# A change to a kernel

A Trainium2 kernel in raw Bass for eight cores. Each change is traced through the code before it is run; then its result is given, and at the end why.

## The inputs

From the reference program:

~~~python
D_MODEL = 2048
BATCH = 4
SEQ = 2048
DEPTH = 1
DEC_BATCH = 128
DEC_SEQ = 4
PAST_LEN = 16384
PAGE_SIZE = 128
POOL_WINDOWS = (2, 4, 8, 16)
N_POOL_GROUPS = len(POOL_WINDOWS)
D_POOL = D_MODEL // 2
POOL_GROUP = D_POOL // N_POOL_GROUPS
POOL_BUF = max(POOL_WINDOWS) - 1
N_HEADS = 4
HEAD_QK = D_MODEL // (2 * N_HEADS)
HEAD_V = D_MODEL // N_HEADS
MLSTM_CHUNK = 64
D_FF = ((8 * D_MODEL // 3 + 255) // 256) * 256
PLE_DIM = 256
EPS = 1e-6
kernel_name = 'hybrid_pool_mlstm_decoder_step'
def setup_inputs(seed: int = 0) -> dict:
    key = jax.random.key(seed)
    ks = jax.random.split(key, 32)
    def nrm(k, shape, scale=1.0):
        return jax.random.normal(k, shape, jnp.float32) * scale
    H, K, V = N_HEADS, HEAD_QK, HEAD_V
    n_in = D_POOL + 2 * H * K + 2 * H * V + 2 * H + 2 * D_MODEL
    return {
        'x_prompt': nrm(ks[0], (BATCH, SEQ, D_MODEL)),
        'x_sample': nrm(ks[1], (DEC_BATCH, DEC_SEQ, D_MODEL)),
        'p_prompt': nrm(ks[2], (DEPTH, BATCH, SEQ, PLE_DIM)),
        'p_sample': nrm(ks[3], (DEPTH, DEC_BATCH, DEC_SEQ, PLE_DIM)),
        'state_pool': nrm(ks[4], (DEPTH, DEC_BATCH, POOL_BUF, D_POOL)),
        'state_C': nrm(ks[5], (DEPTH, DEC_BATCH, H, K, V), 0.5),
        'state_n': nrm(ks[6], (DEPTH, DEC_BATCH, H, K), 0.5),
        'state_m': nrm(ks[7], (DEPTH, DEC_BATCH, H)),
        'g_pre_mix': 1.0 + nrm(ks[8], (DEPTH, D_MODEL), 0.05),
        'w_in': nrm(ks[9], (DEPTH, D_MODEL, n_in), D_MODEL ** -0.5),
        'b_i': nrm(ks[10], (DEPTH, H), 0.1),
        'b_f': jnp.linspace(3.0, 6.0, H, dtype=jnp.float32)[None, :] + nrm(ks[11], (DEPTH, H), 0.1),
        'w_pool_grp': nrm(ks[12], (DEPTH, N_POOL_GROUPS, POOL_GROUP, POOL_GROUP), POOL_GROUP ** -0.5),
        's_pool': 1.0 + nrm(ks[13], (DEPTH, D_POOL), 0.1),
        'g_head': 1.0 + nrm(ks[14], (DEPTH, H, V), 0.05),
        'w_pa': nrm(ks[15], (DEPTH, D_POOL, D_MODEL), D_POOL ** -0.5),
        'w_pb': nrm(ks[16], (DEPTH, H * V, D_MODEL), (H * V) ** -0.5),
        'w_out': nrm(ks[17], (DEPTH, D_MODEL, D_MODEL), D_MODEL ** -0.5),
        'g_post_mix': 1.0 + nrm(ks[18], (DEPTH, D_MODEL), 0.05),
        'g_pre_ffn': 1.0 + nrm(ks[19], (DEPTH, D_MODEL), 0.05),
        'w_gate': nrm(ks[20], (DEPTH, D_MODEL, D_FF), D_MODEL ** -0.5),
        'w_up': nrm(ks[21], (DEPTH, D_MODEL, D_FF), D_MODEL ** -0.5),
        'w_down': nrm(ks[22], (DEPTH, D_FF, D_MODEL), D_FF ** -0.5),
        'g_post_ffn': 1.0 + nrm(ks[23], (DEPTH, D_MODEL), 0.05),
        'w_ple': nrm(ks[24], (DEPTH, PLE_DIM, D_MODEL), PLE_DIM ** -0.5),
        'w_ple_gate': nrm(ks[25], (DEPTH, D_MODEL, D_MODEL), D_MODEL ** -0.5),
    }
~~~

## The kernel

This version passes the check below. Parts that the changes do not touch are left out, as marked.

~~~python
import concourse.bass as bass
import concourse.mybir as mybir
import contextlib
import numpy as np
from concourse.bass_utils import run_bass_kernel_spmd
F32 = mybir.dt.float32
BF16 = mybir.dt.bfloat16
ALU = mybir.AluOpType
AF = mybir.ActivationFunctionType
AX = mybir.AxisListType
DM = 2048
NPFX = 1024
NM = 1024
NS = 64
T = NM + NS
# ... lines 16 to 19 left out
HALO = 16
SBUF_BYTES = 212800
NCONST = 128 + 128 + 64 + 64 + 17 + 64 + 16 + 8 + 4 + 4 + 48
CH = ((0, 352), (352, 368), (720, 368))
UNIT = 1472
# ... lines 25 to 34 left out
    def up(self, name, *event, by=1):
        self.n[name] = self.n.get(name, 0) + by
        self.value_of[(name, *event)] = self.n[name]
        return self.sem(name), by
    def landed(self, name, *event):
        return self.up(name, *event, by=16)
    def at(self, name, *event):
        return self.sem(name), self.value_of.get((name, *event), 1)
class Arena:
# ... lines 44 to 46 left out
    def view(self, off, shape, dt):
        n = 1
        for s in shape[1:]:
            n *= s
        nb = n * dsize(dt)
        assert off % 4 == 0 and off + nb <= self.nbytes, (off, nb, self.nbytes)
        v = self.big[0:shape[0], off // 4: off // 4 + (nb + 3) // 4]
        if dt != F32:
            v = v.bitcast(dt)[:, 0:n]
        if len(shape) == 3:
            v = v.rearrange("p (a b) -> p a b", a=shape[1])
        elif len(shape) == 4:
            v = v.rearrange("p (a b c) -> p a b c", a=shape[1], b=shape[2])
        return v
class Bump:
    def __init__(self, arena, start, limit):
        self.A, self.p, self.q = arena, start, limit
    def alloc(self, shape, dt):
# ... lines 65 to 67 left out
        v = self.A.view(self.p, shape, dt)
        self.p += (n * dsize(dt) + 31) // 32 * 32
        assert self.p <= self.q, ("SBUF overflow", self.p, self.q)
        return v
class Pace:
    def __init__(self, gen, rate):
        self.gen, self.rate, self.acc = gen, rate, 0.0
    def tick(self):
        self.acc += self.rate
        while self.acc >= 1.0:
            self.acc -= 1.0
            next(self.gen, None)
    def rest(self):
        for _ in self.gen:
            pass
def flat(t):
    return t.rearrange("p a b -> p (a b)")
ORDER_K = ("t0 t1 00 10 t2 20 01 t3 11 21 30 t4 31 40 41 02 12 22 32 t5 42 50 51 52 03 13 t6 23 33 43 53 "
           "60 t7 61 62 gg 63 gg 70 gg 71 gg 72 gg 73").split()
KSEQ = [(int(k[0]), int(k[1])) for k in ORDER_K if k[0] not in "tg"]
KLATE = ((7, 1), (7, 2), (7, 3))
ROWS = [(i * 128, 128) for i in range(16)] + [(2048, 64)]
NEXT_X = {0: 5, 1: 6, 2: 7, 5: 8, 6: 9, 7: 10, 8: 11, 9: 12, 10: 13, 11: 14, 12: 15, 13: 16}
XBUF = [i if i < 5 else (i - 5) % 3 for i in range(17)]
KEY_AT = {1: (0, 0), 3: (1, 2), 5: (2, 4), 6: (3, 5)}
STEPS = [(tt, hp) for tt in range(8) for hp in range(2)]
U_ORDER = (6, 7, 4, 5, 2, 3, 0, 1)
WINDOW = (2, 4, 8, 16)
NYP = 9
NW = 4
GU_SEQ = [(fc, c) for c in range(3) for fc in range(NW)] + [(fc, c) for fc in range(NW, 44) for c in range(3)]
DN_SEQ = [(b, c) for b in range(12) for c in range(3)] + [(b, c) for c in range(3) for b in range(12, 16)]
# ... lines 100 to 105 stand in the diff
for _i in range(4, 12):
    PROJ_EVAC += [("proj_act" if (12 + (_i - 4) * 3 + _t) % 2 == 0 else "proj_dve", 12 + (_i - 4) * 4 + _t) for _t in range(3)]
    PROJ_EVAC += [("proj_dve", 12 + (_i - 4) * 4 + 3)]
U_EVAC = []
MIX_LAST = {}
_n = 0
for _k, _c in enumerate(U_ORDER):
    U_EVAC += [_n, _n + 1, _n + 2]
    _n += 3
    if _c % 2 == 1 and _k >= 3:
        _n += 6
        MIX_LAST[_c // 2 + 1] = _n - 1
class Layout:
    def __init__(L, nc, big, ps):
        def din(name, shape):
            return nc.dram_tensor(name, shape, F32, kind="ExternalInput").ap()
        def dout(name, shape):
            return nc.dram_tensor(name, shape, F32, kind="ExternalOutput").ap()
        L.ps = ps
        L.x = din("x", [NPFX + T, DM])
        L.xT_in = din("xT", [48, 128, 368])
        L.pT_in = din("pT", [3, 128, 736])
        L.posh = din("posh", [1, HALO])
        L.spoolT = din("spoolT", [4, 128, 2 * NSEQ * 20])
        L.sC = din("sC", [NSEQ, 4, 256, 512])
        L.snT = din("snT", [4, 128, 32])
        L.smT = din("smT", [1, 64])
        L.smP = din("smP", [4, NSEQ])
        L.cst = din("cst", [128, NCONST])
        L.ghT_in = din("ghT", [128, 16])
        L.g_head = din("g_head", [1, 2048])
        L.wig_t = din("wig_t", [128, 128])
        L.wk_t = din("wk_t", [4, 128, 4096])
        L.wq_t = din("wq_t", [8, 128, 2048])
        L.wv_t = din("wv_t", [16, 128, 2048])
        L.wo_t = din("wo_t", [4, 128, 8192])
        L.wu_t = din("wu_t", [8, 128, 2048])
        L.wpool_t = din("wpool_t", [128, 2048])
        L.wmg_t = din("wmg_t", [16, 128, 7168])
        L.wout_t = din("wout_t", [16, 128, 2048])
        L.wgu_t = din("wgu_t", [44, 128, 4096])
        L.wdn_t = din("wdn_t", [16, 128, 5632])
        L.wpg_t = din("wpg_t", [16, 128, 2304])
        L.y_out = dout("y", [48, 128, 368])
        L.poolP = dout("poolP", [128, 120])
        L.CP = dout("CP", [4, 256, 512])
        L.nP = dout("nP", [128, 8])
        L.mP = dout("mP", [1, 4])
        L.poolS = dout("poolS", [4, 128, 480])
        L.CS = dout("CS", [NSEQ, 4, 256, 512])
# ... lines 156 to 162 stand in the diff
        o = [0]
        def take(n, p=128):
            o[0] += n
            return L.csb[0:p, o[0] - n:o[0]]
        L.identF, L.tri, L.triS, L.onesS = take(128), take(128), take(64, 64), take(64, 64)
        L.selE, L.selT = take(17, 64), take(64, 16)
        L.gT, L.spT, L.bibc, L.bfbc = take(16), take(8), take(4), take(4)
        L.g1T, L.g2T, L.g3T = take(16), take(16), take(16)
        L.sel = L.selE[:, 0:16]
        L.identB = B.alloc([128, 128], BF16)
        L.onesF = B.alloc([128, 128], F32)
        L.onesB = B.alloc([128, 128], BF16)
        L.ghT = B.alloc([128, 16], F32)
        L.kts = B.alloc([64, 4, 256], BF16)
        L.vts = B.alloc([64, 4, 512], BF16)
        L.mhalf = B.alloc([128, 1], F32)
        L.gst = B.alloc([128, 17, 16], F32)
        L.dmbS = B.alloc([64, 4], F32)
        L.bLS = B.alloc([64, 4], F32)
        L.mxrow = B.alloc([1, 64], F32)
        L.bLrow = B.alloc([1, 64], F32)
        L.mrun = B.alloc([1, 4], F32)
        L.emf = B.alloc([128, 4], F32)
        L.scr = B.alloc([128, 96], F32)
        L.ssz = B.alloc([128, 64], F32)
        L.wg = B.alloc([128, 16, 8], BF16)
        L.nZ = B.alloc([128, 4, 2], F32)
        L.emR = B.alloc([128, 64], F32)
        L.decR = B.alloc([128, 64], F32)
        L.dec_t = B.alloc([4, 64], F32)
        L.wkS = B.alloc([64, 4], F32)
        L.mnew_sm = B.alloc([16, 4], F32)
        L.mprevT = B.alloc([4, 16], F32)
        L.BD = B.alloc([4, 4, 16], F32)
        L.icnt = B.alloc([128, 4, HALO], F32)
        L.hT = B.alloc([128, 16, HALO + T], BF16)
        o_R1 = L.o_R1 = B.p
        L.bmT = B.alloc([128, 16, T], BF16)
        L.HnM = A.view(o_R1 + 1536, [128, 16, 8, 128], BF16)
        o_R3 = B.p
        L.kT = B.alloc([128, 8, T], BF16)
        L.aT = L.kT
        o_R2 = B.p
        L.wo_ = [B.alloc([128, 16, 512], BF16) for _ in range(2)]
        L.wkq = [A.view(o_R2 + i * 8192, [128, 16, 256], BF16) for i in range(4)]
        o_R4 = B.p
        L.qT = B.alloc([128, 2, 2, T], BF16)
        L.vtok = B.alloc([128, 9, 1024], BF16)
        o_R5 = B.p
        o_END = SBUF_BYTES
        xst = [A.view(o_R4 + i * 8192, [128, DM], F32) for i in range(3)]
        xst += [A.view(o_R3 + i * 8192, [128, DM], F32) for i in range(2)]
        L.xbuf = [xst[XBUF[i]] for i in range(17)]
        PB = Bump(A, o_R5, o_END)
        L.hTP = PB.alloc([128, 16, NPFX], BF16)
        L.kP = PB.alloc([128, 8, 1024], BF16)
        L.xbf = [A.view(o_R3 + i * 4096, [128, DM], BF16) for i in range(2)]
        L.xjk = A.view(o_R3 + 8192, [128, DM], BF16)
        L.gbuf = A.view(o_R4 + 24576, [128, 9, 32], F32)
        L.pgst = A.view(o_R4 + 24576 + 1152, [128, 8, 4], F32)
        L.psT = [ps[:, i * 1024:(i + 1) * 1024].bitcast(BF16).rearrange("p (a b) -> p a b", a=16) for i in range(2)]
        LB = Bump(A, o_R5, o_END)
        L.Zst = LB.alloc([128, 2, 1024], F32)
        L.Zbf = LB.alloc([128, 2, 1024], BF16)
        L.nbf = LB.alloc([128, 2, 2], BF16)
        o_samp = LB.p
        L.Cb = [LB.alloc([128, 2, 2, 512], BF16) for _ in range(3)]
        L.qe = [LB.alloc([128, 2, 64], BF16) for _ in range(2)]
        L.qn = [LB.alloc([128, 2, 64], F32) for _ in range(2)]
        L.sgo_s = [LB.alloc([128, 4, 64], F32) for _ in range(2)]
        L.Sp_s = [LB.alloc([64, 64], BF16) for _ in range(2)]
        L.ebR = [LB.alloc([128, 64], F32) for _ in range(2)]
        L.ebD = LB.alloc([64, 64], F32)
        L.wkm = LB.alloc([64, 16], F32)
        L.wkmb = [LB.alloc([64, 16], BF16) for _ in range(2)]
        L.nsT = [LB.alloc([128, 2, 16], F32) for _ in range(2)]
        L.hN = LB.alloc([128, 4, 64], F32)
        L.hQ = LB.alloc([128, 4, 64], F32)
        L.dnR = LB.alloc([128, 64], F32)
        L.rsR = LB.alloc([128, 64], F32)
        o_samp_end = LB.p
        L.so = [LB.alloc([128, 512], F32) for _ in range(2)]
        L.bmb = [LB.alloc([128, 512], BF16) for _ in range(3)]
        L.Sp = [LB.alloc([128, 128], BF16) for _ in range(3)]
        L.kw = [LB.alloc([128, 256], BF16) for _ in range(3)]
        L.gh = LB.alloc([128, 2, 512], F32)
        o_misc_end = LB.p
        L.ring = [A.view(o_END - (i + 1) * 4096, [128, 16, 128], BF16) for i in range(8)]
        L.nfree = (o_END - o_misc_end) // 4096
        L.nring = ((8, (o_END - o_samp_end) // 4096))
        L.nring = (8, min(8, L.nring[1]))
        assert L.nfree >= 1 and L.nring[1] >= 3
        UB = Bump(A, o_R2, o_R5)
        L.zT = [UB.alloc([128, 2, T], BF16) for _ in range(2)]
        L.wpl = UB.alloc([128, 8, 256], BF16)
        L.uT = [UB.alloc([128, 2, HALO + T], F32) for _ in range(2)]
        L.sab = [UB.alloc([128, HALO + NM], F32) for _ in range(2)]
        L.ext = [UB.alloc([128, 2, NSEQ, 20], F32) for _ in range(2)]
        L.exab = [UB.alloc([128, NSEQ, 20], F32) for _ in range(2)]
        L.ppst = UB.alloc([128, 8, 15], F32)
        L.psst = UB.alloc([128, 2, 240], F32)
        L.wur = [L.ring[0]] + [UB.alloc([128, 16, 128], BF16) for _ in range(2)]
# ... lines 265 to 268 left out
        assert a_wo + 32768 <= o_samp_end and a_hi + 4096 <= SBUF_BYTES
        L.wmg = [A.view(o_samp_end, [128, 56, 128], BF16), A.view(a_w1, [128, 56, 128], BF16)]
        L.mgT = A.view(o_R2, [128, 16, T], BF16)
        L.sga = [A.view(a_sg + i * 2048, [128, 512], F32) for i in range(2)]
        L.sgb = [A.view(a_sg + 4096 + i * 2048, [128, 512], F32) for i in range(2)]
        wo_at = [a_wo + i * 4096 for i in range(8)] + [a_hi] + [o_samp_end + i * 4096 for i in range(3)] \
            + [a_w1 + i * 4096 for i in range(3)] + [a_sg]
        L.wot = [A.view(a, [128, 16, 128], BF16) for a in wo_at]
        pr_at = [o_R1 + i * 2 * UNIT for i in range((o_R2 - o_R1) // (2 * UNIT))]
        assert len(pr_at) >= NYP + 8
        def unit(a):
            return A.view(a, [128, 368], F32)
        prs = [A.view(a, [128, 2, 368], F32) for a in pr_at]
        L.acc1, L.acc2, L.sqa, L.sqb = prs[0], prs[1], prs[2], prs[3:5]
        L.yp, L.xp = prs[5:5 + NYP], prs[5 + NYP:8 + NYP]
        L.rs1 = unit(o_samp_end + 12288)
        L.rs2 = [unit(a) for a in (a_w1 + 12288, a_sg + 4096, a_sg + 4096 + UNIT)]
        L.h2T = A.view(o_R1 - 2 * 16 * (HALO + T), [128, 16, T], BF16)
        ac_at = (o_R1 + 2 * 44 * 736, o_R1, o_R1 + 44 * 736)
        assert ac_at[0] + 44 * 704 == a_w1 + 8704
        L.actc = [A.view(ac_at[c], [128, 44, CH[c][1]], BF16) for c in range(3)]
        L.wgu = [A.view(a_wo + i * 8192, [128, 32, 128], BF16) for i in range(NW)]
        a_s = a_w1 + 8704
        L.sil = [unit(a_s + i * UNIT) for i in range(2)]
        L.wkm4 = A.view(a_s + 2 * UNIT, [64, 4, 16], F32)
        a_c3 = a_w1 + 12288 + UNIT
        a_k = a_sg + 4096 + 2 * UNIT
        L.kwm = [A.view(a, [64, 256], BF16) for a in (a_c3 + 4096, a_k, a_k + 512)]
        assert a_c3 + 4096 + 512 <= a_sg + 4096 and a_k + 1024 <= a_wo and a_s + 2 * UNIT + 256 <= a_w1 + 12288
        a_cs = a_wo + 32768
        L.Cs = [A.view(a, [128, 2, 512], F32) for a in (a_cs, a_cs + 4096, a_c3)]
        L.usc = unit(a_cs + 8192)
# ... lines 301 to 321 stand in the diff
        if i < 4:
            return L.wq_t[(pair * 2 + i // 2) * 2 + i % 2]
        return L.wv_t[(pair * 2 + (i - 4) // 4) * 4 + (i - 4) % 4]
    def dram_pair(L, d, c, q):
        return d[c * 16 + 2 * q:c * 16 + 2 * q + 2].rearrange("a p n -> p a n")[:, :, 0:CH[c][1]]
def pe_program(pe, L, S):
    up, at, bank = S.up, S.at, L.bank
    def transposed(i):
        n = ROWS[i][1]
        pe.wait_ge(*at("front_act", "scaled", i))
        if i == 0:
            pe.wait_ge(*at("front_dve", "identB"))
        if i >= 2:
            pe.wait_ge(*at("front_dve", "hT", i - 2))
        for kc in range(16):
            src = L.HnM[:, kc, i, :] if i < 8 else L.xbf[i % 2][0:n, kc * 128:(kc + 1) * 128]
            ins = pe.transpose(L.psT[i % 2][:, kc, 0:n], src, L.identB[0:n, 0:n])
        ins.then_inc(*up("front_pe", "xT", i))
    def key_prefix(tt, q):
        j = KSEQ.index((tt, q))
# ... lines 342 to 345 left out
        for kc in range(16):
# ... lines 347 to 376 left out
    def gates_sample():
# ... lines 378 to 380 left out
        for kc in range(16):
            ins = pe.matmul(gps[0:64, 0:8], L.hT[:, kc, HALO + NM:HALO + T], L.wg[:, kc, :], start=kc == 0, stop=kc == 15)
# ... lines 383 to 405 left out
        for _ in range(4):
# ... lines 407 to 411 left out
    for k in ORDER_K:
        if k[0] == "t":
            transposed(int(k[1]))
        elif k == "gg":
            gg = gg or gates(L.hTP, 0, 0)
            next(gg, None)
        else:
            key_prefix(int(k[0]), int(k[1]))
    for _ in gg:
# ... lines 421 to 439 left out
    def scalars():
        yield from gates(L.hT, HALO, 8)
# ... lines 442 to 445 left out
    next(gg)
    for j in range(24):
        blk, (t0, n) = j // 3, CH[j % 3]
# ... lines 449 to 453 left out
        for kc in range(16):
            ins = pe.matmul(bank(j % 6, n), w[:, kc, :], L.hT[:, kc, HALO + t0:HALO + t0 + n], start=kc == 0, stop=kc == 15)
        ins.then_inc(*up("key_pe", "kT", j))
        next(gg, None)
    for _ in gg:
# ... lines 459 to 461 left out
    def sample_prep(h):
        hp = h % 2
        c0 = HALO + NM
# ... lines 465 to 469 left out
        elif h == 2:
# ... lines 471 to 484 left out
        for dc in range(2):
            pe.transpose(ktr[0:64, dc * 128:(dc + 1) * 128], L.kT[:, h * 2 + dc, NM:T], L.identB)
        for dc in range(2):
            pe.matmul(mb7[0:64, 128:192], L.kT[:, h * 2 + dc, NM:T], L.qT[:, hp, dc, NM:T], start=dc == 0, stop=dc == 1)
        pe.matmul(mb7[:, 192:256], L.onesF[0:64, :], L.ebD, start=True, stop=True).then_inc(*up("sample_pe", h, "prep"))
        yield
    def sample_units(v):
# ... lines 492 to 506 left out
        ins.then_inc(*up("sample_pe", "unit", v))
# ... lines 508 to 534 left out
    def projections(pair, banks, side):
# ... lines 536 to 548 left out
        for i in range(12):
            w = L.ring[i % nr]
            pe.wait_ge(*at("ring%d" % (i % nr), pair, i))
            if i < 4:
                for t0, n in CH:
                    free_bank(j)
                    for kc in range(16):
                        ins = pe.matmul(bank(banks[j % nb], n), w[:, kc, :], L.hT[:, kc, HALO + t0:HALO + t0 + n],
# ... lines 557 to 561 left out
            else:
                h = pair * 2 + (i - 4) // 4
                for t3 in range(3):
                    free_bank(j)
                    b_ = bank(banks[j % nb])
                    for t_ in range(3):
                        tt = t3 * 3 + t_
                        n = 128 if tt < 8 else 64
                        c0 = HALO + tt * 128
# ... lines 571 to 590 left out
    def prompt(pair, side):
# ... lines 592 to 606 left out
        def out_gate(i, k0, k1):
            tt, hp = STEPS[i]
            c0 = HALO + tt * 128
# ... lines 610 to 692 left out
    def mix(g, banks, nu):
        for c in (2 * g, 2 * g + 1):
            for t0, n in CH:
                if g:
                    free_u(nu)
                elif nu >= 4:
# ... lines 699 to 709 left out
    for k, c in enumerate(U_ORDER):
        pe.wait_ge(*at("wu%d" % (k % 3), k))
        for t0 in (0, 368, 736):
# ... lines 713 to 724 left out
    it = 0
    for c in range(16):
        w = L.wmg[c % 2]
        pe.wait_ge(*at("wmg%d" % (c % 2), c))
        for t0, n in ((0, 512), (512, 512), (1024, 64)):
# ... lines 730 to 736 left out
            for kc in range(16):
                ins = pe.matmul(pga, w[:, kc, :], L.hT[:, kc, HALO + t0:HALO + t0 + n], start=kc == 0, stop=kc == 15)
# ... lines 739 to 741 left out
            for kc in range(16):
                ins = pe.matmul(pgb, w[:, 16 + kc, :], L.hT[:, kc, HALO + t0:HALO + t0 + n], start=kc == 0, stop=kc == 15)
# ... lines 744 to 757 left out
    def column_sums(c, which, acc, pb):
        n = CH[c][1]
        pe.wait_ge(*at("out_dve", which, c))
        pe.matmul(bank(pb, n), L.onesF, acc, start=True, stop=True).then_inc(*up("out_pe", which, c))
    def norm1(c, pb):
        column_sums(c, "acc1", L.acc1[:, 0, 0:CH[c][1]], pb)
    def norm2(c, pb):
        column_sums(c, "acc2", L.acc2[:, 0, 0:CH[c][1]], pb)
    for c in range(3):
        t0, n = CH[c]
# ... lines 768 to 798 left out
    for it, (fc, c) in enumerate(GU_SEQ):
        w = L.wgu[fc % NW]
        t0, n = CH[c]
# ... lines 802 to 829 left out
    def norm3(c):
        n = CH[c][1]
        pe.wait_ge(*at("down_dve", "acc", DN_LAST[c]))
        if c == 0:
            pe.wait_ge(*at("state_dve", "C", 63))
        else:
            pe.wait_ge(*at("down_dve", "rs3", c - 1))
        pe.matmul(bank(6, n), L.onesF, L.acc3[c][:, 0:n], start=True, stop=True).then_inc(*up("down_pe", "acc3", c))
    for it, (b, c) in enumerate(DN_SEQ):
# ... lines 839 to 843 left out
        if it >= 6:
            pe.wait_ge(*at("down_act", "f", it - 6))
        for kc in range(44):
            ins = pe.matmul(bank(it % 6, n), L.wdt[b % 4][:, kc, :], L.actc[c][:, kc, :], start=kc == 0, stop=kc == 43)
        ins.then_inc(*up("down_pe", "f", it))
        if b == 12 and c > 0:
            norm3(c - 1)
    for it, (b, c) in enumerate(PL_SEQ):
        t0, n = CH[c]
        bb = (it % 3) * 2
        pg, pp = bank(bb, n), bank(bb + 1, n)
        w = L.wpt[b % 6]
        if c == 0:
            pe.wait_ge(*at("wpt%d" % (b % 6), b))
        if b == 0:
            pe.wait_ge(*at("pT%d" % c))
        if it < 3:
            pe.wait_ge(*at("down_act", "f", 43 + 2 * it))
        else:
            pe.wait_ge(*at("ple_dve", "e", it - 3))
        for k in range(2):
            pe.matmul(pp, w[:, 16 + k, :], L.pTt[c][:, k, 0:n], start=k == 0, stop=k == 1)
# ... lines 866 to 872 stand in the diff
def act_program(act, L, S):
    up, at, landed, bank = S.up, S.at, S.landed, L.bank
    def square_sum(i):
        n = ROWS[i][1]
        act.wait_ge(*at("x%d" % XBUF[i], i))
        if i == 0:
            act.wait_ge(*at("front_dve", "zeros"))
        if i < 8:
            junk, src = L.HnM[:, :, i, :], L.xbuf[i].rearrange("p (a b) -> p a b", a=16)
        else:
            junk, src = L.xjk[0:n, :], L.xbuf[i][0:n, :]
        act.activation(junk, src, AF.Square, accum_out=L.ssz[0:n, i:i + 1]).then_inc(*up("front_act", "ss", i))
    def scaled(i):
        n = ROWS[i][1]
        if i < 8:
            dst, src = L.HnM[:, :, i, :], L.xbuf[i].rearrange("p (a b) -> p a b", a=16)
        else:
            dst, src = L.xbf[i % 2][0:n, :], L.xbuf[i][0:n, :]
# ... lines 891 to 902 left out
        to = lambda a: L.gst[:, s0:s0 + 8, a:a + 4]
# ... lines 904 to 920 left out
        zf, e, sp, dl = (L.scr[0:64, a:a + 4] for a in (54, 58, 62, 74))
        b_ps = bank(7)[0:64, 16:20]
        to = lambda a: L.gst[0:64, 16, a:a + 4]
# ... lines 924 to 927 left out
        act.activation(sp, e, AF.Ln, bias=1.0).then_inc(*up("gate_act", 16, "sp"))
        act.wait_ge(*at("gate_dve", 16, "bLS"))
        act.activation(to(8), b_ps, AF.Exp, scale=-1.0).then_inc(*up("gate_act", 16, "eb"))
# ... lines 931 to 944 left out
        for _ in range(4):
# ... lines 946 to 949 left out
    for k in ORDER_K:
# ... lines 951 to 954 left out
        elif k == "gg":
            gg = gg or gates(0)
            next(gg, None)
    for _ in gg:
# ... lines 959 to 972 left out
    next(gg)
    for j in range(24):
        t0, n = CH[j % 3]
# ... lines 976 to 978 left out
        next(gg, None)
    for _ in gg:
        pass
    def sample_prep(h):
# ... lines 983 to 991 left out
        act.copy(L.kts[:, h, :], ktr[0:64, 0:256]).then_inc(*up("sample_act", h, "kts"))
# ... lines 993 to 1000 left out
        act.activation(L.rsR, L.rsR, AF.Exp, scale=-0.5).then_inc(*up("sample_act", h, "rs"))
# ... lines 1002 to 1009 left out
    def projections(pair, banks, side):
        nb = len(banks)
        j = 0
        for i in range(12):
            if i < 4:
                for t0, n in CH:
                    if j % 2 == 0:
# ... lines 1017 to 1020 left out
                        act.copy(L.qT[:, i // 2, i % 2, t0:t0 + n], bank(banks[j % nb], n)).then_inc(*up("proj_act", pair, j))
# ... lines 1022 to 1024 left out
            else:
                hp, c = (i - 4) // 4, (i - 4) % 4
                cs = slice(hp * 512 + c * 128, hp * 512 + (c + 1) * 128)
                for t3 in range(3):
                    if (12 + (i - 4) * 3 + t3) % 2 == 0:
                        act.wait_ge(*at("proj_pe", pair, j))
                        bv = bank(banks[j % nb], 384).rearrange("p (a b) -> p a b", b=128)
                        if t3 < 2:
                            act.copy(L.vtok[:, t3 * 3:t3 * 3 + 3, cs], bv).then_inc(*up("proj_act", pair, j))
                        else:
                            act.copy(L.vtok[:, 6:8, cs], bv[:, 0:2, :])
                            act.copy(L.vtok[0:64, 8, cs], bv[0:64, 2, :]).then_inc(*up("proj_act", pair, j))
# ... lines 1037 to 1042 left out
    def prompt(pair, side):
        bps = bank(3)[:, 256:512].bitcast(BF16).rearrange("p (a b) -> p a b", b=128)
        act.wait_ge(*at("proj_dve", pair, 43))
        act.copy(flat(L.Zbf), flat(L.Zst)).then_inc(*up("step_act", pair, "Zbf", -1))
# ... lines 1047 to 1051 left out
        def norm_and_state(i):
# ... lines 1053 to 1061 left out
            if tt < 7:
                act.wait_ge(*at("step_dve", pair, "Z", i))
                act.copy(L.Zbf[:, hp, :], L.Zst[:, hp, :]).then_inc(*up("step_act", pair, "Zbf", i))
        def to_features(i):
# ... lines 1066 to 1070 left out
            act.copy(L.bmT[:, h * 4:(h + 1) * 4, tt * 128:(tt + 1) * 128], bps).then_inc(*up("step_act", pair, "bmT", i))
# ... lines 1072 to 1099 left out
    for k, c in enumerate(U_ORDER):
        for t0 in (0, 368, 736):
# ... lines 1102 to 1105 left out
            act.copy(L.uT[(c // 2) % 2][:, c % 2, t0:t0 + 368], bank(ub[nu % 4], 368)).then_inc(*up("pool_act", "bank", nu))
# ... lines 1107 to 1111 left out
    it = 0
    for c in range(16):
        for t0, n in ((0, 512), (512, 512), (1024, 64)):
# ... lines 1115 to 1130 left out
        t0, n = CH[c]
# ... lines 1132 to 1147 left out
    for c in range(3):
        n = CH[c][1]
        for q in range(8):
# ... lines 1151 to 1165 left out
            else:
                if q >= 2:
                    act.wait_ge(*at("out_dve", "acc1", c, q - 1))
                elif c > 0:
# ... lines 1170 to 1173 left out
            act.copy(L.yp[m % NYP][:, :, 0:n], pv).then_inc(*up("out_act", "y", m))
    for it, (fc, c) in enumerate(GU_SEQ):
        n = CH[c][1]
        if it == 1:
            rsqrt(L.rs1[:, 0:CH[2][1]], "rs1", 2)
            rsqrt(L.rs2[1][:, 0:CH[1][1]], "rs2", 1)
        if it == 8:
            rsqrt(L.rs2[2][:, 0:CH[2][1]], "rs2", 2)
        s_ = L.sil[it % 2][:, 0:n]
        act.wait_ge(*at("gu_dve", "gate", it))
        act.activation(s_, s_, AF.Silu).then_inc(*up("gu_act", it))
        if 1 <= it < 8:
            residual(2, it - 1)
            if it == 7:
                residual(2, 7)
    def rsqrt3(c):
        dst = L.rs3[:, 0:CH[c][1]]
        act.wait_ge(*at("down_dve", "rs3", c))
        act.activation(dst, dst, AF.Ln).then_inc(*up("down_act", "ln", c))
# ... lines 1193 to 1201 stand in the diff
        act.wait_ge(*at("down_pe", "f", it))
        if it == 0:
            act.wait_ge(*at("gu_dve", "act", 131))
            for k in range(3):
                act.wait_ge(*at("Cs%d" % k, "out", 63 - (63 - k) % 3))
        if b == 0:
            act.activation(L.acc3[c][:, 0:n], pb, AF.Square).then_inc(*up("down_act", "sq", it))
        else:
# ... lines 1210 to 1221 stand in the diff
            if b >= 12:
                for k in DN_POST[b - 12]:
                    features(c - 1, k)
    todo = iter(range(16))
    for it, (b, c) in enumerate(PL_SEQ):
        n = CH[c][1]
# ... lines 1228 to 1233 stand in the diff
        if 2 <= it < 12:
            for _ in range(PL_POST[it - 2]):
                features(2, next(todo))
def dve_program(dve, L, S):
    up, at, bank = S.up, S.at, L.bank
    dve.memset(L.onesF, 1.0).then_inc(*up("front_dve", "onesF"))
    dve.memset(L.mhalf, -0.5).then_inc(*up("front_dve", "mhalf"))
    dve.memset(L.onesB, 1.0).then_inc(*up("front_dve", "onesB"))
    dve.memset(L.mrun, 0.0).then_inc(*up("gate_dve", "mrun", -1))
    dve.memset(L.ssz, 0.0).then_inc(*up("front_dve", "ssz"))
    dve.memset(flat(L.gst), 0.0).then_inc(*up("front_dve", "zeros"))
    dve.wait_ge(*at("cst"))
    dve.tensor_copy(L.identB, L.identF).then_inc(*up("front_dve", "identB"))
    def transposed(i):
        n = ROWS[i][1]
        if i < 8:
            dst = L.hTP[:, :, i * 128:(i + 1) * 128]
        else:
            dst = L.hT[:, :, HALO + (i - 8) * 128:HALO + (i - 8) * 128 + n]
# ... lines 1253 to 1255 left out
    def key_prefix(tt, q, scaled):
        j = KSEQ.index((tt, q))
# ... lines 1258 to 1302 left out
        zf, sp, lf, ig, dl = (L.scr[0:64, a:a + 4] for a in (54, 62, 66, 70, 74))
# ... lines 1304 to 1356 left out
    for k in ORDER_K:
        if k[0] == "t":
            transposed(int(k[1]))
        elif k == "gg":
            gg = gg or gates(0)
            next(gg, None)
# ... lines 1363 to 1370 left out
        else:
            tq = (int(k[0]), int(k[1]))
            assert scaled == (tq in KLATE)
            key_prefix(*tq, scaled)
    for _ in gg:
# ... lines 1376 to 1383 left out
    dve.tensor_copy(L.hT[:, :, 0:HALO], L.hTP[:, :, NPFX - HALO:NPFX]).then_inc(*up("front_dve", "halo"))
# ... lines 1385 to 1401 left out
    next(gg)
    for j in range(24):
        t0, n = CH[j % 3]
# ... lines 1405 to 1408 left out
        next(gg, None)
    for _ in gg:
# ... lines 1411 to 1413 left out
    def sample_prep(h):
# ... lines 1415 to 1429 left out
        dve.tensor_tensor(q4(L.qe[hp]), q4(L.qT[:, hp, :, NM:T]), em4, ALU.mult).then_inc(*up("sample_dve", h, "qe"))
# ... lines 1431 to 1439 left out
    def sample_fin(h):
# ... lines 1441 to 1464 left out
        dve.tensor_tensor(L.bmT[:, h * 4:(h + 1) * 4, NM:T], L.hN, L.rsR.unsqueeze(1).broadcast_to([128, 4, 64]), ALU.mult).then_inc(
# ... lines 1466 to 1582 left out
    def window_means(k, c):
# ... lines 1584 to 1589 left out
        dve.tensor_copy(e[:, j, :, 15:19], u[:, HALO + NM:HALO + T].rearrange("p (s j) -> p s j", j=4)).then_inc(
            *up("pool_dve", "ext", c))
        cur, step, bi = u[:, 0:HALO + NM], 1, 0
        while step < w:
# ... lines 1594 to 1596 left out
            dve.tensor_tensor(nxt[:, step:], cur[:, step:], cur[:, 0:HALO + NM - step], ALU.add).then_inc(
# ... lines 1598 to 1601 left out
        dve.tensor_tensor(hd[:, 0:HALO], cur[:, HALO:2 * HALO], L.icnt[:, g, :], ALU.mult).then_inc(*up("pool_dve", "head", c))
# ... lines 1603 to 1605 left out
        dve.tensor_tensor(z[:, 0:HALO], hd[:, 0:HALO], u[:, HALO:2 * HALO], ALU.subtract)
        dve.scalar_tensor_tensor(z[:, HALO:NM], cur[:, 2 * HALO:], 1.0 / w, u[:, 2 * HALO:HALO + NM], ALU.mult, ALU.subtract).then_inc(
# ... lines 1608 to 1617 left out
        dve.scalar_tensor_tensor(z[:, NM:T].rearrange("p (s j) -> p s j", j=4), cur[:, :, 15:19], 1.0 / w, e[:, j, :, 15:19],
                                 ALU.mult, ALU.subtract).then_inc(*up("pool_dve", "z", c))
    side.rate = 0.6
    for k, c in enumerate(U_ORDER):
        for _ in range(3):
# ... lines 1623 to 1625 left out
    it = 0
    for c in range(16):
        for t0, n in ((0, 512), (512, 512), (1024, 64)):
# ... lines 1629 to 1655 left out
    def fold(which, acc, c):
        n = CH[c][1]
        dve.wait_ge(*at("out_dve", which, c, 7))
        dve.tensor_tensor(acc[:, 0, 0:n], acc[:, 0, 0:n], acc[:, 1, 0:n], ALU.add).then_inc(*up("out_dve", which, c))
    def mean_eps(dst, which, sums, c, pb):
        n = CH[c][1]
        dve.wait_ge(*at("out_pe", sums, c))
        dve.tensor_scalar(dst[:, 0:n], bank(pb, n), 1.0 / DM, EPS, ALU.mult, ALU.add).then_inc(*up("out_dve", which, c))
# ... lines 1664 to 1677 left out
    for c in range(3):
        for q in range(8):
# ... lines 1680 to 1699 left out
            elif q >= 1:
# ... lines 1701 to 1724 left out
    for it, (fc, c) in enumerate(GU_SEQ):
# ... lines 1726 to 1738 left out
        if it in (0, 4, 8):
# ... lines 1740 to 1751 left out
            dve.wait_ge(*at("out_act", "h2T", 2, 7))
        dve.tensor_tensor(L.actc[c][:, fc, :], s_, u_, ALU.mult).then_inc(*up("gu_dve", "act", it))
        if 1 <= it < 8:
            residual(2, it - 1)
            if it >= 3:
                add2(2, it - 2)
            if it == 7:
                residual(2, 7)
                add2(2, 6)
                add2(2, 7)
                fold("acc2", L.acc2, 2)
        if it >= 12:
            side.tick()
    side.rest()
    def mean_eps3(c):
        n = CH[c][1]
        dve.wait_ge(*at("down_pe", "acc3", c))
        if c > 0:
            dve.wait_ge(*at("down_dve", "f", c - 1, 15))
# ... lines 1771 to 1781 stand in the diff
        dve.wait_ge(*at("down_dve", "f", c, b))
        dve.tensor_tensor(x_, x_, f_, ALU.add).then_inc(*up("down_dve", "x2", c, b))
    for it, (b, c) in enumerate(DN_SEQ):
        n = CH[c][1]
        if b > 0:
            a3 = L.acc3[c][:, 0:n]
            dve.wait_ge(*at("down_act", "sq", it))
            if b == 1:
                dve.wait_ge(*at("down_act", "sq", DN_SEQ.index((0, c))))
            else:
                dve.wait_ge(*at("down_dve", "acc", DN_SEQ.index((b - 1, c))))
            dve.tensor_tensor(a3, a3, L.sq3[it % 2][:, 0:n], ALU.add).then_inc(*up("down_dve", "acc", it))
        if c > 0:
            if b == 12:
                mean_eps3(c - 1)
            if b >= 12:
                for k in DN_POST[b - 12]:
                    residual3(c - 1, k)
    todo = iter(range(16))
    for it, (b, c) in enumerate(PL_SEQ):
# ... lines 1802 to 1804 left out
        if 2 <= it < 12:
            for _ in range(PL_POST[it - 2]):
                residual3(2, next(todo))
        s_, y_ = L.sg[it % 4][:, 0:n], L.yb[it % 6][:, 0:n]
# ... lines 1809 to 1813 left out
        dve.wait_ge(*at("down_dve", "x2", c, b))
        dve.tensor_tensor(y_, s_, L.x2c[c][:, b, :], ALU.add).then_inc(*up("ple_dve", "y", it))
def pool_program(pool, L, S):
    up, at, landed, bank = S.up, S.at, S.landed, L.bank
# ... lines 1818 to 1846 left out
    def state_load(v):
        h, s2 = v // 8, v % 8
        if v >= 3:
            pool.wait_ge(*at("sample_pe", "unit", v - 3))
# ... lines 1851 to 1853 left out
    def samples(pair):
        for h in (pair * 2, pair * 2 + 1):
# ... lines 1856 to 1858 left out
            sg = L.sgo_s[h % 2]
            pool.tensor_tensor(sg, sg, L.ghT[:, h * 4:h * 4 + 4].unsqueeze(2).broadcast_to([128, 4, 64]), ALU.mult).then_inc(
# ... lines 1861 to 1940 left out
    for k, c in enumerate(U_ORDER):
        g, j = c // 2, c % 2
        for _ in range(3):
# ... lines 1944 to 1948 left out
        pool.tensor_copy(L.ppst[:, c, :], L.uT[g % 2][:, j, HALO + NM - 15:HALO + NM]).then_inc(*up("pool_pool", "ppst", c))
# ... lines 1950 to 1987 left out
    for it, (fc, c) in enumerate(GU_SEQ):
# ... lines 1989 to 1994 left out
    for b in range(1, 4):
        pool.wait_ge(*at("gu_pe", 1, GU_SEQ.index((40 + b, 2))))
# ... lines 1997 to 2001 left out
    for it, (b, c) in enumerate(DN_SEQ):
# ... lines 2003 to 2012 left out
    for it, (b, c) in enumerate(PL_SEQ):
# ... lines 2014 to 2016 left out
def sp_program(sp, L, S):
    at, landed = S.at, S.landed
    def x_load(i):
        r0, n = ROWS[i]
        sp.dma_start(out=L.xbuf[i][0:n, :], in_=L.x[r0:r0 + n, :]).then_inc(*landed("x%d" % XBUF[i], i))
    x_load(0)
    sp.dma_start(out=L.csb, in_=L.cst).then_inc(*landed("cst"))
    for i in range(1, 5):
        x_load(i)
    sp.dma_start(out=L.ghT, in_=L.ghT_in).then_inc(*landed("ghT"))
# ... lines 2027 to 2029 left out
    sp.dma_start(out=L.emR, in_=L.smT.partition_broadcast(128).rearrange("p a b -> p (a b)")).then_inc(*landed("emR"))
    sp.dma_start(out=L.mprevT, in_=L.smP).then_inc(*landed("mprev"))
    sp.wait_ge(*at("gate_dve", 16, "mnew"))
    sp.dma_start(out=L.mS, in_=L.dec_t[:, 32:48]).then_inc(*landed("out"))
    sp.wait_ge(*at("gate_dve", "mrun", 15))
    sp.dma_start(out=L.mP, in_=L.mrun).then_inc(*landed("out"))
# ... lines 2036 to 2054 left out
        sp.dma_start(out=flat(L.gh), in_=L.g_head[:, pair * 1024:(pair + 1) * 1024].partition_broadcast(128).rearrange(
            "p a b -> p (a b)")).then_inc(*landed("gh", pair))
# ... lines 2057 to 2067 left out
    for _ in range(44):
# ... lines 2069 to 2073 left out
    sp.dma_start(out=L.nP, in_=flat(L.nZ)).then_inc(*landed("out"))
    sp.dma_start(out=flat(L.icnt)[:, 0:HALO], in_=L.posh.partition_broadcast(128).rearrange("p a b -> p (a b)")).then_inc(
        *landed("posh"))
    side.rate = 0.6
    for k, c in enumerate(U_ORDER):
# ... lines 2079 to 2087 left out
        for _ in range(3):
# ... lines 2089 to 2093 left out
    sp.dma_start(out=L.poolP, in_=flat(L.ppst)).then_inc(*landed("poolP"))
# ... lines 2095 to 2101 left out
        sp.dma_start(out=L.xp[m % 3][:, :, 0:CH[c][1]], in_=L.dram_pair(L.xT_in, c, q)).then_inc(*landed("xp%d" % (m % 3), c, q))
# ... lines 2103 to 2110 left out
        sp.dma_start(out=L.Cs[u % 3], in_=L.sC[u % 16, u // 16].rearrange("(dc p) e -> p dc e", p=128)).then_inc(
            *landed("Cs%d" % (u % 3), "in", u))
    def state_updates():
        sp.wait_ge(*at("out_pe", "y", 23))
        for u in range(3):
            state_in(u)
        yield
        for u in range(64):
            sp.wait_ge(*at("state_dve", "C", u))
            sp.dma_start(out=L.CS[u % 16, u // 16].rearrange("(dc p) e -> p dc e", p=128), in_=L.Cs[u % 3]).then_inc(
                *landed("Cs%d" % (u % 3), "out", u))
            if u + 3 < 64:
                sp.wait_ge(*at("Cs%d" % (u % 3), "out", u))
                state_in(u + 3)
            yield
    side = Pace(state_updates(), 66.0 / 118)
    for it in range(len(GU_SEQ)):
        if 1 <= it < 6:
            x1_load(2, it + 2)
# ... lines 2130 to 2172 stand in the diff
    for k in range(2):
        sp.wait_ge(*at("ns%d" % k, "out", 2 + k))
        sp.wait_ge(*at("CP%d" % k, 1))
    sp.wait_ge(*at("poolS", 0))
    sp.wait_ge(*at("poolP"))
    for k in range(3):
        sp.wait_ge(*at("Cs%d" % k, "out", 63 - (63 - k) % 3))
    for k in range(6):
        sp.wait_ge(*at("y%d" % k, 47 - (47 - k) % 6))
def build_program(value_of):
    nc = bass.Bass("TRN2", target_bir_lowering=False)
    with contextlib.ExitStack() as stack:
        big = stack.enter_context(nc.sbuf_tensor("big", [128, SBUF_BYTES // 4], F32))
        ps = stack.enter_context(nc.psum_tensor("ps", [128, 4096], F32))
        L = Layout(nc, big, ps)
        S = Counts(nc, stack, value_of)
        block = stack.enter_context(nc.Block())
        @block.tensor
        def _(eng):
# ... lines 2192 to 2210 left out
def _consts(g_pre_mix, s_pool, b_i, b_f, g3):
# ... lines 2212 to 2227 left out
    put(np.ascontiguousarray(sel.T))
    put(g_pre_mix.reshape(16, 128).T)
    put(s_pool.reshape(8, 128).T)
    put(np.broadcast_to(b_i.reshape(1, 4), (128, 4)))
    put(np.broadcast_to(b_f.reshape(1, 4), (128, 4)))
    for g in g3:
        put(g.reshape(16, 128).T)
    assert o == NCONST
    return {"cst": c}
_CH = ((0, 352), (352, 368), (720, 368))
def _pieces(a):
    k = a.shape[1] // 128
    o = np.zeros((3, k, 128, 368), np.float32)
    for c, (t0, n) in enumerate(_CH):
        o[c, :, :, 0:n] = a[t0:t0 + n].T.reshape(k, 128, n)
# ... lines 2243 to 2246 left out
def kernel(x_prompt, x_sample, p_prompt, p_sample, state_pool, state_C, state_n, state_m,
# ... lines 2248 to 2258 left out
    shared = {
# ... lines 2260 to 2269 left out
        "g_head": f32(g_head).reshape(1, 2048), "ghT": np.ascontiguousarray(f32(g_head).reshape(16, 128).T),
# ... lines 2271 to 2273 left out
    for c in range(8):
# ... lines 2275 to 2283 left out
        m.update({
# ... lines 2285 to 2292 left out
            "smT": np.ascontiguousarray(state_m[sl].T).reshape(1, 64),
            "smP": np.ascontiguousarray(state_m[sl].T),
# ... lines 2295 to 2310 left out
    for c in range(8):
# ... lines 2312 to 2315 left out
        y = np.concatenate([yt[k, :, :, 0:n].reshape(DM, n).T for k, (t0, n) in enumerate(_CH)], 0)
# ... lines 2317 to 2326 left out
        m_s[0, sl] = r["mS"].T
    return (yp, ys, pool_p, C_p, n_p, m_p, pool_s, C_s, n_s, m_s)
~~~

## The check

Each version is built for the chip and then run in the instruction-level simulator with its race detector on. The run must end, and the outputs must be finite and agree with the reference within bounds. A version can fail by a data race, a semaphore race, a deadlock, NaN or inf, wrong values, a read of memory that it has not written, or a refusal by the build. The simulator fills memory that was never written with NaN and refuses most reads of bytes that still belong to an earlier tile.

## Change 1, to the kernel above

~~~diff
--- before.py
+++ after.py
@@ -100,6 +100,8 @@
 PL_SEQ = [(b, c) for c in range(3) for b in range(6)] + [(b, c) for b in range(6, 16) for c in range(3)]
 PL_POST = (1, 2, 1, 2, 2, 1, 2, 2, 1, 2)
 DN_POST = ((), (0, 1, 2, 3, 4), (5, 6, 7, 8, 9, 10), (11, 12, 13, 14, 15))
+DN_KEPT = 12
+FBACK = ((0, 2), (2, 3), (3, 5), (5, 9), (9, 12))
 DN_LAST = [DN_SEQ.index((15, c)) for c in range(3)]
 PROJ_LAST = [3 * i + 2 if i < 4 else 12 + (i - 4) * 4 + 3 for i in range(12)]
 PROJ_EVAC = [("proj_act" if j % 2 == 0 else "proj_dve", j) for j in range(12)]
@@ -156,7 +158,7 @@
         L.nS = dout("nS", [4, 128, 32])
         L.mS = dout("mS", [4, NSEQ])
         L.x1s = nc.dram_tensor("x1s", [3, 128, 16 * 368], F32).ap()
-        L.fsc = nc.dram_tensor("fsc", [3, 128, 16 * 368], F32).ap()
+        L.fsc = nc.dram_tensor("fsc", [128, DN_KEPT * 368], F32).ap()
         A = L.A = Arena(big, SBUF_BYTES)
         B = Bump(A, 0, SBUF_BYTES)
         L.csb = B.alloc([128, NCONST], F32)
@@ -301,21 +303,30 @@
         wd_at = [SBUF_BYTES - 11264, a_wo, a_wo + 11264, a_wo + 22528]
         assert a_cs + 8192 + UNIT <= wd_at[0]
         L.wdt = [A.view(a, [128, 44, 128], BF16) for a in wd_at]
-        L.x2T = A.view(o_R1 - 2 * 16 * (HALO + T), [128, 16, T], BF16)
+        a_h = o_R1 - 2 * 16 * (HALO + T)
+        L.x2T = [A.view(a_h + 32 * CH[c][0], [128, 16, CH[c][1]], BF16) for c in range(3)]
         un_at = [a_s + i * UNIT for i in range((a_wo - a_s) // UNIT)] \
             + [wd_at[3] + 11264 + i * UNIT for i in range((wd_at[0] - wd_at[3] - 11264) // UNIT)]
         assert len(un_at) >= 15, len(un_at)
         dun = [unit(a) for a in un_at[0:15]]
         L.fst, L.acc3, L.sq3, L.rs3 = dun[7:10], dun[10:13], dun[13:15], dun[6]
-        L.fr5 = [A.view(a_s + i * 2 * UNIT, [128, 736], F32) for i in range(3)]
+        late = [ac_at[k] + 64 * CH[k][1] for k in range(2)]
+        assert late[0] + 5 * UNIT <= ac_at[0] + 88 * CH[0][1] and late[1] + 6 * UNIT <= ac_at[1] + 88 * CH[1][1]
+        assert late[0] >= ac_at[0] + 44 * CH[0][1] and a_h + 23552 + 8 * UNIT <= o_R1
+        f_at = [[a_h + b * 1408 for b in range(16)],
+                [a_h + 23552 + b * UNIT for b in range(8)] + [a_s + k * UNIT for k in range(4)]
+                + [late[0] + k * UNIT for k in range(4)],
+                [a_s + 4 * UNIT, a_s + 5 * UNIT, late[0] + 4 * UNIT, late[1] + 4 * UNIT, late[1] + 5 * UNIT]
+                + [a_s + k * UNIT for k in range(4)] + [late[0] + k * UNIT for k in range(3)] + [late[1] + k * UNIT for k in range(4)]]
+        L.fh = [[A.view(a, [128, CH[c][1]], F32) for a in f_at[c]] for c in range(3)]
+        L.fback = [A.view(f_at[2][b0], [128, (b1 - b0) * CH[2][1]], F32) for b0, b1 in FBACK]
         L.x2c = [A.view(ac_at[c], [128, 16, CH[c][1]], F32) for c in range(3)]
         wpt_at = [wd_at[i] + k * 4608 for i in range(3) for k in range(2)]
         L.wpt = [A.view(a, [128, 18, 128], BF16) for a in wpt_at]
         L.pTt = [A.view(wd_at[i] + 9216, [128, 2, 368], BF16) for i in range(3)]
         ey = ac_at[2] + 16 * 368 * 4
         L.yb = [unit(ey + i * UNIT) for i in range(6)]
-        ey = ac_at[1] + 16 * 368 * 4
-        L.sg = [unit(ey + i * UNIT) for i in range(4)]
+        L.sg = dun[13:15] + dun[7:9]
     def bank(L, i, n=512):
         return L.ps[:, i * 512: i * 512 + n]
     def q_or_v(L, pair, i):
@@ -866,7 +877,7 @@
         for kc in range(16):
             if b == 0:
                 pe.wait_ge(*at("down_act", "x2T", c, kc))
-            ins = pe.matmul(pg, w[:, kc, :], L.x2T[:, kc, t0:t0 + n], start=kc == 0, stop=kc == 15)
+            ins = pe.matmul(pg, w[:, kc, :], L.x2T[c][:, kc, :], start=kc == 0, stop=kc == 15)
         ins.then_inc(*up("ple_pe", it))
         if it == 1:
             norm3(2)
@@ -1193,9 +1204,8 @@
         act.wait_ge(*at("down_act", "ln", c))
         act.activation(dst, dst, AF.Exp, scale=-0.5).then_inc(*up("down_act", "rs3", c))
     def features(c, b):
-        t0, n = CH[c]
         act.wait_ge(*at("down_dve", "x2", c, b))
-        act.copy(L.x2T[:, b, t0:t0 + n], L.x2c[c][:, b, :]).then_inc(*up("down_act", "x2T", c, b))
+        act.copy(L.x2T[c][:, b, :], L.x2c[c][:, b, :]).then_inc(*up("down_act", "x2T", c, b))
     for it, (b, c) in enumerate(DN_SEQ):
         n = CH[c][1]
         pb = bank(it % 6, n)
@@ -1210,12 +1220,15 @@
             if it >= 5:
                 act.wait_ge(*at("down_dve", "acc", it - 2))
             act.activation(L.sq3[it % 2][:, 0:n], pb, AF.Square).then_inc(*up("down_act", "sq", it))
-        f_ = L.fst[it % 3][:, 0:n]
-        if it >= 3:
-            act.wait_ge(*at("fst%d" % (it % 3), it - 3))
-        act.copy(f_, pb).then_inc(*up("down_act", "f", it))
-        act.wait_ge(*at("down_act", "f", it))
-        act.dma_start(out=L.fsc[c][:, b * n:(b + 1) * n], in_=f_).then_inc(*landed("fst%d" % (it % 3), it))
+        if c < 2 or b >= DN_KEPT:
+            act.copy(L.fh[c][b], pb).then_inc(*up("down_act", "f", it))
+        else:
+            f_ = L.fst[b % 3][:, 0:n]
+            if b >= 3:
+                act.wait_ge(*at("fst%d" % (b % 3), b - 3))
+            act.copy(f_, pb).then_inc(*up("down_act", "f", it))
+            act.wait_ge(*at("down_act", "f", it))
+            act.dma_start(out=L.fsc[:, b * n:(b + 1) * n], in_=f_).then_inc(*landed("fst%d" % (b % 3), b))
         if c > 0:
             if b == 12:
                 rsqrt3(c - 1)
@@ -1228,6 +1241,10 @@
         act.wait_ge(*at("ple_pe", it))
         if it >= 4:
             act.wait_ge(*at("ple_dve", "y", it - 4))
+        elif it < 2:
+            act.wait_ge(*at("down_dve", "acc", 47))
+        else:
+            act.wait_ge(*at("fst%d" % (it - 2), it + 7))
         act.activation(L.sg[it % 4][:, 0:n], bank((it % 3) * 2, n), AF.Sigmoid).then_inc(*up("ple_act", it))
         if it == 1:
             rsqrt3(2)
@@ -1771,11 +1788,15 @@
         dve.tensor_scalar(L.rs3[:, 0:n], bank(6, n), 1.0 / DM, EPS, ALU.mult, ALU.add).then_inc(*up("down_dve", "rs3", c))
     def residual3(c, b):
         n = CH[c][1]
-        f_, x_ = L.fr5[(b // 2) % 3][:, (b % 2) * n:(b % 2 + 1) * n], L.x2c[c][:, b, :]
+        f_, x_ = L.fh[c][b], L.x2c[c][:, b, :]
         if b == 0:
             dve.wait_ge(*at("down_act", "rs3", c))
-        if b % 2 == 0:
-            dve.wait_ge(*at("fr%d" % ((b // 2) % 3), c, b // 2))
+        if c == 2 and b < DN_KEPT:
+            for k, (b0, b1) in enumerate(FBACK):
+                if b == b0:
+                    dve.wait_ge(*at("fback%d" % k))
+        else:
+            dve.wait_ge(*at("down_act", "f", DN_SEQ.index((b, c))))
         if b % 4 == 0:
             dve.wait_ge(*at("x2c%d" % (b // 4), c))
         dve.scalar_tensor_tensor(f_, f_, L.g3T[:, b:b + 1], L.rs3[:, 0:n], ALU.mult, ALU.mult).then_inc(*up("down_dve", "f", c, b))
@@ -2130,43 +2151,36 @@
         if it >= 12:
             side.tick()
     side.rest()
-    def f_load(c, q):
-        n = CH[c][1]
-        if q >= 3:
-            sp.wait_ge(*at("down_dve", "x2", c, 2 * (q - 3) + 1))
-        elif c > 0:
-            sp.wait_ge(*at("down_dve", "x2", c - 1, 2 * (6 + q if q < 2 else 5) + 1))
-        for b in (2 * q, 2 * q + 1):
-            it = DN_SEQ.index((b, c))
-            sp.wait_ge(*at("fst%d" % (it % 3), it))
-        sp.dma_start(out=L.fr5[q % 3][:, 0:2 * n], in_=L.fsc[c][:, 2 * q * n:(2 * q + 2) * n]).then_inc(*landed("fr%d" % (q % 3), c, q))
+    def f_back(k):
+        b0, b1 = FBACK[k]
+        n = CH[2][1]
+        for b in range(b0, b1):
+            sp.wait_ge(*at("fst%d" % (b % 3), b))
+        if k == 0:
+            sp.wait_ge(*at("Cs2", "out", 62))
+        if k == 3:
+            sp.wait_ge(*at("down_dve", "x2", 1, 11))
+        if k == 4:
+            sp.wait_ge(*at("down_dve", "x2", 1, 14))
+        sp.dma_start(out=L.fback[k], in_=L.fsc[:, b0 * n:b1 * n]).then_inc(*landed("fback%d" % k))
     def x2_loads(c):
         n = CH[c][1]
         sp.wait_ge(*at("down_pe", "f", DN_SEQ.index((15, c))))
-        if c == 0:
-            sp.wait_ge(*at("Cs2", "out", 62))
         for q in range(4):
             for k in (2 * q, 2 * q + 1):
                 sp.wait_ge(*at("x1s%d" % ((c * 8 + k) % 3), c, k))
             sp.dma_start(out=flat(L.x2c[c][:, 4 * q:4 * q + 4, :]), in_=L.x1s[c][:, 4 * q * n:(4 * q + 4) * n]).then_inc(
                 *landed("x2c%d" % q, c))
-            if q < 3:
-                f_load(c, q)
-    for it, (b, c) in enumerate(DN_SEQ):
-        if b >= 12 and c > 0:
-            for k in DN_POST[b - 12]:
-                if k % 2 == 1 and k // 2 + 3 < 8:
-                    f_load(c - 1, k // 2 + 3)
-        if b == 15:
-            x2_loads(c)
-    todo = iter(range(16))
+    f_back(0)
+    x2_loads(0)
+    f_back(1)
+    x2_loads(1)
+    f_back(2)
+    f_back(3)
+    f_back(4)
+    x2_loads(2)
     for it, (b, c) in enumerate(PL_SEQ):
         n = CH[c][1]
-        if 2 <= it < 12:
-            for _ in range(PL_POST[it - 2]):
-                k = next(todo)
-                if k % 2 == 1 and k // 2 + 3 < 8:
-                    f_load(2, k // 2 + 3)
         sp.wait_ge(*at("ple_dve", "y", it))
         sp.dma_start(out=L.y_out[c * 16 + b][:, 0:n], in_=L.yb[it % 6][:, 0:n]).then_inc(*landed("y%d" % (it % 6), it))
     sp.wait_ge(*at("out"))
~~~

### Trace

1. The hunks, in order.
 - Tables: `DN_KEPT = 12`, `FBACK` (five block ranges).
 - DRAM: `fsc` becomes `[128, 12*368]`.
 - Layout: `x2T` is split per chunk; `fr5` is dropped; `late`, `f_at`, `fh` and `fback` are added; `sg` moves to `dun[13:15] + dun[7:9]`.
 - PE: the gate matmul reads `L.x2T[c][:, kc, :]`.
 - ACT: `features` writes `x2T[c]`. The down copy goes to `fh[c][b]`, or through `fst[b % 3]` and `fsc` for c=2, b<12. New waits come before the first four sigmoids.
 - DVE: `residual3` reads `fh`, with `fback%d` or `down_act f` waits in place of `fr%d`.
 - SP: `f_load` is replaced by `f_back`, and the order is fixed.

2. Byte map of the hT area. hT is 16·1104·2 = 35328 bytes, so `a_h` = o_R1−35328.
 - `x2T[0]` is at +0..11264, `x2T[1]` at +11264..23040, `x2T[2]` at +23040..34816.
 - `fh[0][b]` has a 1408-byte step and ends at +22528. `fh[1][0..7]` is at +23552..35328, ending exactly at o_R1, as the assert states.
 - `h2T` occupies this area until the gate/up matmuls end. ACT at it=0 executes `act.wait_ge(*at("gu_dve", "act", 131))` before the first `fh` write, and product 131 follows matmul 131. That closes the reuse.

3. Does `features(0,b)` destroy an `fh[0]` block that is still needed? It writes b·704..(b+1)·704, which lies in `fh[0][b//2]`.
 - For b=0 that is `fh[0][0]`, for b=7 `fh[0][3]`, for b=15 `fh[0][7]`.
 - It waits for `x2` of (0,b). DVE produced that after reading blocks 0..b, and `down_dve` is one cumulative count. b//2 ≤ b always, so it closes.
 - `features(1,b)` lies over `fh[0][8..15]` and waits for `x2` (1,b), later than `x2` (0,15). `features(2,b)` lies over `fh[1][0..7]` and waits for `x2` (2,b), later than all of chunk 1. Both close.

4. The late areas. actc[0] is at o_R1+64768, 30976 bytes; x2c[0] takes 22528 of it. `late[0]` starts there, and five units reach 29888.
 - actc[1] is at o_R1, 32384 bytes; x2c[1] takes 23552, and `late[1]` plus six units ends at 32384 exactly. Neither meets x2c.
 - `fh[1][12..15]` is written at items 40..43, after `down_pe f` 40 and later. The last actc[0] matmul is item 39, and the Trainium skill's TensorE page has matmuls complete in program order.
 - `fh[2][12..15]` at `late[1]` is written at items 44..47, after actc[1]'s last reader, item 43. Closed.

5. The a_s units. ac_at[0]+30976 equals a_s = a_w1+8704, by the kept assert.
 - Units 0..5 run a_w1+8704..17536. They cover `sil`, `wkm4`, `rs2[0]` and most of Cs[2] (a_w1+13760..17856).
 - `fh[1][8..11]` takes units 0..3 at items 25, 28, 31, 34. ACT already waited at it=0 for product 131 and for `Cs0/1/2 out` 63, 61, 62, hence for every state update.
 - rs3 is `dun[6]` and fst is `dun[7:10]`, outside units 0..5. Lines 265 to 268, which fix a_wo, are left out. The assert on a_k gives a_wo ≥ a_sg+8064 and the assert on a_c3 gives a_sg ≥ a_w1+14272, so at least 9 units fit below a_wo and units 0..5 are `dun[0:6]`.

6. The staged copies of chunk 2. `fst[b % 3]` is reused after `at("fst%d" % (b % 3), b - 3)`.
 - b=0,1,2 need no wait; b=3 waits fst0 ≥16; b=11 waits fst2 at event 8, value 48.
 - Only one DMA per semaphore is in flight, so 16·k means landed, as the Trainium skill's DMA page requires for semaphores shared by transfers.
 - ACT waits on its own `f` before `act.dma_start`. `fsc` columns 0..11·368+368 fit. SP's `f_back` waits for each block's `fst` before reading DRAM: k=3 waits b=5,6,7,8; k=4 waits 9,10,11. Closed.

7. Are the `fback` targets contiguous and free?
 - k=0: units a_s+4, a_s+5. SP waits `Cs2 out` 62 explicitly, the wait that used to be in `x2_loads(0)`.
 - k=1: late[0]+4, after `x2_loads(0)` waited for matmul item 39.
 - k=2: late[1]+4..5, after `x2_loads(1)` waited for item 43.
 - k=3: a_s+0..3, which holds `fh[1][8..11]`; waits `x2` (1,11).
 - k=4: late[0]+0..2, which holds `fh[1][12..14]`; waits `x2` (1,14). `fh[1][15]` at late[0]+3 is not touched.
 All lists step by UNIT, and 368·4 = UNIT, so each view equals its blocks.

8. Does every `residual3` have its data? For c<2 it waits `down_act f` of (b,c). For c=2 it waits `fback` at b=0,2,3,5,9, so blocks 0..11 are covered; b=12..15 wait for `f`. The removed `fr` waits have no remaining user. The in-place multiply is followed by the kept wait on `down_dve f` before the add.

9. The moved `sg`. Items 0 and 1 write sq3[0] and sq3[1]; the last readers are DVE sums 46 and 47, and both items wait `acc` 47.
 - Items 2 and 3 write fst[0] and fst[1]; their last DMAs are b=9 and b=10, and `it + 7` gives exactly 9 and 10.
 - From item 4 the `y` wait of it−4 holds. The old `sg` place is now `late[1]`, with no leftover user among the printed lines.

10. Can the SP order lock up? f_back(0) needs fst events 0 and 1, from items 2 and 5. x2_loads(0) needs item 39; x2_loads(1) needs item 43.
 - DVE then needs x2c of chunk 1 at item 45, already issued. f_back(3) needs `x2` (1,11), done by DVE at item 47 after `sq` 47; nothing there waits on a later SP load.
 - ACT's features(1) at items 45..47 waits for DVE only, and DVE's sums wait for ACT `sq` issued before them. For item 47, `sq` and `f` come before features(1,11..15).
 - x2_loads(2) then serves `residual3(2, ...)` at PL items 2..11. PE's item 0 needs x2T[0] only, written at items 41..43. No cycle appears.

11. Remaining points. PL matmul moving operand `x2T[c][:, kc, :]` is 352 or 368 bf16 columns within one bank, matching `pg`. ACT reads PSUM and writes fp32 SBUF, which is legal. PE bank reuse still waits `down_act f`, which both branches raise. SP's queue has five new semaphores and loses three. Lines 1809 to 1813, with part of DVE's use of `sg`, are left out; the item numbers and waits shown agree with four buffers.

12. No fault was found. The riskiest access is `f_back(3)` writing over `fh[1][8..11]`, closed by the wait on `x2` (1,11); next is `features(0,b)` inside `fh[0]`, closed by the wait on `x2` (0,b). The forecast is a pass, with residual doubt over the omitted address lines.

Verdict before the run: it passes the check (chance of passing: 90 in 100).

### Result

The version failed with a semaphore race.

~~~text
SemaphoreRace: SP (I-27102) increments semaphore 229:x2c0 from 16 to 32 and is not ordered after DVE (I-25367)'s wait for it >= 16, which can be met by SP (I-27087) (incremented it to 16) and also by this update: on hardware the wait may pass after either.
~~~

## Trying a fix

Semaphore 229, `x2c0`, counts 16 for `x2_loads(0)` and 32 for `x2_loads(1)`. DVE's first wait, in `residual3(0, 0)`, asks for 16, and the second load may be what meets it. Before change 1, SP reached `x2_loads(1)` only after the `f_load` calls of chunk 0, which wait for DVE's `x2` counts. The new sequence `x2_loads(0)`, `f_back(1)`, `x2_loads(1)` has no such wait: SP waits only for `fst`, `x1s` and `down_pe` item 43, and none of them follows the first load. `x2c1` to `x2c3` have the same slip. Chunk 2 is covered by `f_back(4)`, whose wait on `x2` (1,14) follows DVE's four waits. The repair can order each later load after the landing of the one that the wait counted; a wait on SP at each `q` does so without tying the load to DVE.

~~~diff
--- before.py
+++ after.py
@@ -2170,4 +2170,6 @@
             for k in (2 * q, 2 * q + 1):
                 sp.wait_ge(*at("x1s%d" % ((c * 8 + k) % 3), c, k))
+            if c > 0:
+                sp.wait_ge(*at("x2c%d" % q, c - 1))
             sp.dma_start(out=flat(L.x2c[c][:, 4 * q:4 * q + 4, :]), in_=L.x1s[c][:, 4 * q * n:(4 * q + 4) * n]).then_inc(
                 *landed("x2c%d" % q, c))
~~~

Each `x2c` load of chunk 1 now follows the full 16 of chunk 0 on the same semaphore, so the later increment cannot stand in for the earlier one. The added waits name loads that SP itself issued earlier and that need nothing further, so no cycle arises; for chunk 2 they are already met. No bytes move. `fst` reuse waits on its previous landing and each `fback` semaphore is raised once. What remains is a fault hidden behind this one or in left-out lines. Chance of passing: 88 in 100.

The patched version passed the check.

The run confirms that ordering each later load behind the previous landing on the same `x2c` semaphore satisfies the check; the patched version was not run on a chip. The patch cures the fault: only the earlier load can now meet DVE's wait for 16. It gives up the overlap of the chunk 0 and chunk 1 loads on one semaphore. For chunk 2 the wait is redundant, since `f_back(4)` already orders it.

## Why change 1 failed

An increment that a wait did not count is safe when it is ordered after that wait, or after the increments that the wait counted. The Trainium skill's DMA page gives the reason on a chip: a later DMA's early increments can fill an earlier count, so DVE could read blocks not yet landed.

Before the change, `f_load(0, 7)` waited for x2 (0, 9), past DVE's waits on `x2c0` to `x2c2`. Inside `x2_loads(1)`, `f_load(1, 0)` waited for x2 (0, 13), which covered `x2c3`.

The trace in hindsight. The false step is step 12, which found no fault and forecast a pass. Step 10 came closest to the fault. Its finding that no cycle appears holds, but it ran the new SP order only for lock-up and said "x2c of chunk 1 at item 45, already issued", treating an early load as harmless. That `x2c%d` is reused across chunks was never examined. Step 6 applied the rule of one DMA in flight per semaphore to `fst`, and the same test was not made for `x2c`.

Step 1 noted that `f_load` goes, but the waits that went with it were never listed. Asking what now tells SP either that DVE has passed its wait on `x2c0` or that chunk 0's load has landed would have found no line. The patched version supplies the second.

Step 8 asked whether every `residual3` has its data, yet it followed only the `f` blocks. The kept wait on `x2c%d`, which guards the other operand, was not tested, so its question was left half answered.

To carry over. When a DMA-issuing loop is replaced by a straight list of loads, look at each semaphore that is raised again and find the waits that ask for an earlier count. The later load must be ordered after such a wait, or after the increments that the wait counts, either directly or through other waits. List what each removed wait ordered besides its own buffer.
